# A change to a kernel

A Trainium2 kernel in Tile. Each change is traced through the code before it is run; then its result is given, and at the end why.

## The inputs

From the reference program:

~~~python
D_MODEL = 1024
BATCH = 1
SEQ = 512
DEPTH = 1
MOBA_HEADS = 8
MOBA_HEAD_DIM = 64
MOBA_WIDTH = MOBA_HEADS * MOBA_HEAD_DIM
MOBA_BLOCK = 256
MOBA_TOPK = 3
MOBA_QCHUNK = 128
HGRN_HEADS = 4
HGRN_KDIM = 128
HGRN_VDIM = 128
HGRN_WIDTH = HGRN_HEADS * HGRN_VDIM
HGRN_CHUNK = 64
LOG_DECAY_MASK = -1e4
EXP_CLIP = 30.0
REL_BUCKETS = 32
REL_MAX_DIST = 2048
PLE_DIM = 256
RMS_EPS = 1e-6
NEG_INF = -1e30
IN_COLS = (MOBA_WIDTH,) * 4 + (HGRN_HEADS * HGRN_KDIM,) * 2 + (HGRN_WIDTH,) * 2 + (D_MODEL,) * 2
IN_WIDTH = sum(IN_COLS)
kernel_name = 'hybrid_moba_hgrn2_gated_merge'
_drawn_inputs = setup_inputs
def setup_inputs(seed: int = 0) -> dict:
    key = jax.random.key(seed)
    ks = jax.random.split(key, 14)
    f32 = jnp.float32
    nrm = lambda k, shp: jax.random.normal(k, shp, f32)
    return {
        'x': nrm(ks[0], (BATCH, SEQ, D_MODEL)),
        'p': nrm(ks[1], (DEPTH, BATCH, SEQ, PLE_DIM)),
        'norm_gain': 1.0 + 0.05 * nrm(ks[2], (DEPTH, D_MODEL)),
        'w_in': nrm(ks[3], (DEPTH, D_MODEL, IN_WIDTH)) * D_MODEL ** -0.5,
        'q_norm_gain': 1.0 + 0.05 * nrm(ks[4], (DEPTH, MOBA_HEAD_DIM)),
        'k_norm_gain': 1.0 + 0.05 * nrm(ks[5], (DEPTH, MOBA_HEAD_DIM)),
        'rel_bias': 0.5 * nrm(ks[6], (REL_BUCKETS, MOBA_HEADS)),
        'hgrn_lb_logits': 0.1 * nrm(ks[7], (DEPTH, HGRN_HEADS * HGRN_KDIM)),
        'hgrn_out_gain': 1.0 + 0.05 * nrm(ks[8], (DEPTH, HGRN_WIDTH)),
        'w_up_a': nrm(ks[9], (DEPTH, MOBA_WIDTH, D_MODEL)) * MOBA_WIDTH ** -0.5,
        'w_up_b': nrm(ks[10], (DEPTH, HGRN_WIDTH, D_MODEL)) * HGRN_WIDTH ** -0.5,
        'w_out': nrm(ks[11], (DEPTH, D_MODEL, D_MODEL)) * D_MODEL ** -0.5,
        'w_ple': nrm(ks[12], (DEPTH, PLE_DIM, D_MODEL)) * PLE_DIM ** -0.5,
        'w_ple_gate': nrm(ks[13], (DEPTH, D_MODEL, D_MODEL)) * D_MODEL ** -0.5,
    }
def setup_inputs(seed=0):
    import zlib
    import numpy as np
    out = dict(_drawn_inputs(seed))
    spreads = {}
    factors = {'q_norm_gain': 8.0, 'k_norm_gain': 8.0, 'rel_bias': 3.077, 'hgrn_out_gain': 4.29}
    for name, (base, spread) in spreads.items():
        noise = np.random.default_rng([zlib.crc32(name.encode()), seed]).standard_normal(out[name].shape)
        drawn = base * np.exp(spread * noise) if base else spread * noise
        out[name] = jnp.asarray(drawn.astype(out[name].dtype))
    for name, factor in factors.items():
        out[name] = (out[name] * factor).astype(out[name].dtype)
    return out
~~~

## The kernel

This version passes the check below.

~~~python
import math
from contextlib import ExitStack
import numpy as np
import concourse.bass as bass
import concourse.tile as tile
from concourse import mybir
from concourse._compat import with_exitstack
from concourse.masks import make_identity
F32 = mybir.dt.float32
R = mybir.dt.float32r
I32 = mybir.dt.int32
AF = mybir.ActivationFunctionType
OP = mybir.AluOpType
AX = mybir.AxisListType
S = 512
D = 1024
KD = D // 128
NT = S // 128
HEADS = 8
HPAIRS = 4
GH = 4
PLE = 256
EPS = 1e-6
NEG = -1e30
LEVELS = (16, 8, 4, 2, 1)
STEPS = ((0, 1, 2), (3,))
PACE = (20.0, 21.0)
HP = 2.5
H0 = 8.0
HOP = 10.0
BESIDE = 30.0
LD = 2
LATE = 3
EARLY = (2, 3, 4, 5)
WARM = 9
XN = (0.6,) * 7 + (2.0, 0.6)
ORDER = [("bg", 0), ("ag", 0), ("bf", 1), ("bg", 1), ("ag", 1), ("gb", 0), ("bf", 2), ("gb", 1), ("gb", 2), ("bg", 2), ("ag", 2),
         ("gb", 3), ("bf", 3), ("gb", 4), ("gb", 5), ("bg", 3), ("ag", 3), ("ga", 0), ("ga", 1), ("gb", 6), ("gb", 7),
         ("ga", 4), ("ga", 2), ("ga", 3), ("ga", 5), ("ga", 6), ("ga", 7)] + [("ub", i) for i in range(KD)]
AHEAD = 150
FAR = 10
ENG = {mybir.EngineType.PE}
FIRST = {mybir.EngineType.Activation, mybir.EngineType.DVE, mybir.EngineType.SP}
NSMALL = 18
@with_exitstack
def hybrid_layer_kernel(
    ctx: ExitStack,
    tc: tile.TileContext,
    xT: bass.AP,
    xhead: bass.AP,
    pT: bass.AP,
    smalls: bass.AP,
    ed: bass.AP,
    masks: bass.AP,
    w_tok: bass.AP,
    w_tr: bass.AP,
    w_up: bass.AP,
    w_o: bass.AP,
    w_g: bass.AP,
    w_p: bass.AP,
    out: bass.AP,
):
    nc = tc.nc
    V, A, G, PE = nc.vector, nc.scalar, nc.gpsimd, nc.tensor
    cst = ctx.enter_context(tc.tile_pool(name="cst", bufs=1))
    sb = ctx.enter_context(tc.tile_pool(name="sb", bufs=1))
    psum = ctx.enter_context(tc.tile_pool(name="psum", bufs=1, space=bass.MemoryType.PSUM))
    ctx.enter_context(tc.manual_schedule(engines=ENG))
    scratch = ctx.enter_context(tc.tile_pool(name="scratch", bufs=2, space=bass.MemoryType.DRAM))
    BUFS = {"w": 2, "wh": 3, "wl": 3, "A": 16, "X": 16, "YB": 8, "H": 12, "T": 3, "Q": 4, "KT": 2, "SG": 4, "VV": 4, "s32": 1, "st": 1, "N": 1, "ps": 8}
    def unit(tag, name, dt=F32, shape=(128, 512)):
        return sb.tile(list(shape), dt, tag=tag, bufs=BUFS[tag], name=name)
    def bank(tag, name):
        return psum.tile([128, 512], F32, tag=tag, bufs={"mm": 3, "g": 2, "a": 3}[tag], name=name)
    now = [0.0]
    sides = []
    done = set()
    def spawn(gen, after=0.0):
        sides.append([now[0] + after, gen])
    def run_due():
        again = True
        while again:
            again = False
            for s_ in list(sides):
                w = s_[0]
                if callable(w):
                    if not w():
                        continue
                elif w > now[0]:
                    continue
                again = True
                try:
                    y = next(s_[1])
                    s_[0] = y if callable(y) else now[0] + y
                except StopIteration:
                    sides.remove(s_)
    def tick(us):
        now[0] += us
        run_due()
    def cost(us):
        now[0] += us
    def in_order(inst):
        tc.stamp_issue_order_token(inst.ins, "side")
    dense = []
    def held(inst):
        tc.add_manual_dep(inst.ins, dense[-1].ins.name,
                          mybir.DependencyInfo(mybir.DependencyClass.NoSync, mybir.DependencyReason.SCHED_ONLY))
        return inst
    def held_from(us, insts, until=None):
        def later():
            for inst in insts if until not in done else []:
                held(inst)
            yield 0.0
        spawn(later(), us)
    def drain(name):
        while name not in done:
            tick(0.5)
    sm = cst.tile([128, NSMALL], F32, name="sm")
    mkf = cst.tile([128, 32 + 32 * len(LEVELS)], F32, name="mkf")
    xr = []
    def load_x(k0, k1):
        for k in range(k0, k1):
            t = unit("H", f"xr{k}")
            nc.sync.dma_start(t, xT[k])
            xr.append(t)
    pb = cst.tile([128, 9, 512], F32, name="pb")
    xfirst = pb[:, 0, 0:272]
    raw0 = unit("w", "wf0", shape=(128, 2, 512))
    A.preload_act_table_set("natural_log_exp_and_others")
    with tc.high_priority():
        nc.scalar.dma_start(sm, smalls)
    warm = bank("g", "warm")
    one = nc.const_aps.tensor(1.0, (128, 128), F32)
    for i in range(WARM):
        PE.matmul(warm[:, 0:128], one, one, start=True, stop=True)
    epsc = cst.tile([128, 1], F32, name="epsc")
    V.memset(epsc, EPS)
    onec = cst.tile([128, 1], F32, name="onec")
    V.memset(onec, 1.0)
    ident = cst.tile([128, 128], F32, name="ident")
    make_identity(nc, ident)
    sc = cst.tile([128, NT, 128], F32, name="sc")
    G.memset(sc, 0.0)
    gain = sm[:, 0:8]
    kgain = sm[:, 9:10]
    ogain = sm[:, 10:14]
    lbl = sm[:, 14:18]
    eye = mkf[:, 0:32]
    mk = mkf[:, 32:].bitcast(I32).rearrange("p (l t) -> p l t", l=len(LEVELS))
    qgain = cst.tile([128, 1], F32, name="qgain")
    lb = cst.tile([128, 6, GH], F32, name="lb")
    lbv, ln1mlb = lb[:, 3], lb[:, 5]
    def lower_bound():
        V.tensor_scalar(qgain, sm[:, 8:9], 0.125, None, op0=OP.mult)
        V.tensor_copy(lb[:, 0], lbl)
        V.tensor_sub(lb[:, 1], lbl, lb[:, 0])
        A.activation(lb[:, 1], lb[:, 1], AF.Exp)
        V.reciprocal(lb[:, 2], lb[:, 1])
        V.tensor_mul(lb[:, 2], lb[:, 1], lb[:, 2])
        V.tensor_sub(lb[:, 3], lb[:, 2], lb[:, 2])
        V.tensor_scalar(lb[:, 4], lb[:, 3], -1.0, 1.0, op0=OP.mult, op1=OP.add)
        A.activation(lb[:, 5], lb[:, 4], AF.Ln)
    def split(hi, lo, src):
        A.activation(hi, src, AF.Copy)
        V.tensor_tensor(lo, src, hi.bitcast(F32), op=OP.subtract)
    def scale_split(hi, lo, src, g):
        A.activation(hi, src, AF.Copy, scale=g)
        V.scalar_tensor_tensor(lo, src, g, hi.bitcast(F32), op0=OP.mult, op1=OP.subtract)
    wseq, wraw, wtile, wpos = [], [], [], [0]
    late = []
    def w_sequence():
        wseq.extend((w_tok[g, kp], 2, 512) for g, kp in ((2, 0), (3, 0), (2, 1), (2, 2), (2, 3), (3, 1), (3, 2), (3, 3)))
        wseq.extend([(w_tr[0], KD, 128), (w_tr[4], KD, 128)])
        wseq.extend((w_tok[g, kp], 2, 512) for g in (0, 1) for kp in range(4))
        for kind, i in ORDER:
            if kind == "bf":
                wseq.extend([(w_tr[i], KD, 128), (w_tr[4 + i], KD, 128)])
            elif kind == "ub":
                wseq.append((w_up[i, 1], 4, 128))
            else:
                wseq.append((w_tr[{"bg": 12, "ag": 8, "ga": 16, "gb": 24}[kind] + i], KD, 128))
        for n in range(KD):
            wseq.append((w_up[n, 0], 4, 128))
        late.append(len(wseq))
        for n in range(KD):
            wseq.append((w_o[n], KD, 128))
        for n in range(KD):
            wseq.append((w_g[n], KD, 128))
    w_sequence()
    def w_load(upto):
        while len(wraw) <= min(upto, len(wseq) - 1):
            ap, kn, cols = wseq[len(wraw)]
            if len(wraw) >= late[0] or len(wraw) in EARLY:
                raw = unit("VV", f"wf{len(wraw)}", shape=(128, 2, 512)).rearrange("p a b -> p (a b)").rearrange(
                    "p (k c) -> p k c", k=kn)
            else:
                raw = unit("w", f"wf{len(wraw)}", shape=(128, kn, cols))
            (G if len(wraw) >= FAR else nc.sync).dma_start(raw, ap)
            wraw.append(raw)
    def w_split(upto):
        while len(wtile) <= min(upto, len(wseq) - 1):
            i = len(wtile)
            w_load(i)
            ap, kn, cols = wseq[i]
            hi = unit("wh", f"wh{i}", R, (128, kn, cols))
            lo = unit("wl", f"wl{i}", R, (128, kn, cols))
            split(hi, lo, wraw[i])
            wtile.append((hi, lo))
    def weight(ap, ahead=LD):
        i = wpos[0]
        wpos[0] += 1
        assert wseq[i][0] is ap or str(wseq[i][0]) == str(ap), i
        w_load(i + ahead + (LATE if i + ahead + LATE >= late[0] else 0))
        w_split(i + ahead)
        return wtile[i]
    def mm3(ps, wh, wl, xh, xl, kn, us=0.227):
        n, tot = 0, 3 * kn
        for k in range(kn):
            for a, b in ((wh, xh), (wh, xl), (wl, xh)):
                dense.append(PE.matmul(ps, a[:, k, :], b[k], start=(n == 0), stop=(n == tot - 1)))
                n += 1
            tick(3 * us)
    def sigmoid(dst, src):
        A.activation(dst, src, AF.Exp, scale=-1.0)
        A.activation(dst, dst, AF.Ln, bias=onec[:, 0:1])
        A.activation(dst, dst, AF.Exp, scale=-1.0)
    def rsqrt(y, t, ms):
        A.activation(t, ms, AF.Ln, bias=epsc[:ms.shape[0], 0:1])
        A.activation(y, t, AF.Exp, scale=-0.5)
        V.scalar_tensor_tensor(t, ms, EPS, y, op0=OP.add, op1=OP.mult)
        V.tensor_tensor(t, t, y, op=OP.mult)
        V.tensor_scalar(t, t, -0.5, 1.5, op0=OP.mult, op1=OP.add)
        V.tensor_tensor(y, y, t, op=OP.mult)
    def token_sums(sq, tmp, scale):
        V.transpose(tmp, sq)
        part = sb.tile([128, 16], F32, tag="n16", bufs=2, name="npart")
        V.tensor_reduce(part, tmp.rearrange("p (j c) -> p j c", c=32), axis=AX.X, op=OP.add)
        quad = sb.tile([32, 16, 4], F32, tag="n64", bufs=2, name="nquad")
        for i in range(4):
            A.activation(quad[:, :, i], part[32 * i:32 * i + 32], AF.Copy, scale=scale)
        ms = sb.tile([32, 16], F32, tag="n16", bufs=2, name="nms")
        V.tensor_reduce(ms, quad, axis=AX.X, op=OP.add)
        return ms
    def token_factor(ms):
        y = sb.tile([32, 16], F32, tag="n16b", bufs=2, name="ny")
        t = sb.tile([32, 16], F32, tag="n16b", bufs=2, name="nt")
        rsqrt(y, t, ms)
        return y
    def token_spread(dst, y):
        wide = sb.tile([128, 16], F32, tag="n16", bufs=2, name="nwide")
        for i in range(4):
            A.activation(wide[32 * i:32 * i + 32], y, AF.Copy)
        V.transpose(dst, wide[:, :, None].to_broadcast([128, 16, 32]))
    wraw.append(raw0)
    with tc.high_priority():
        nc.sync.dma_start(xfirst, xhead)
        for i in range(2):
            nc.sync.dma_start(raw0[:, 0, 256 * i:256 * i + 256], wseq[0][0][:, 0, 256 * i:256 * i + 256])
        x0 = unit("H", "xr0")
        xr.append(x0)
        nc.sync.dma_start(x0[:, 256:512], xT[0][:, 256:512])
        raw1 = unit("w", "wf1", shape=(128, 2, 512))
        wraw.append(raw1)
        nc.sync.dma_start(raw1[:, 0], wseq[1][0][:, 0])
        load_x(1, 2)
        nc.sync.dma_start(raw0[:, 1], wseq[0][0][:, 1])
        nc.sync.dma_start(raw1[:, 1], wseq[1][0][:, 1])
        load_x(2, 3)
    gh, gl, xh, xl = [], [], [], []
    rt = cst.tile([128, NT], F32, name="rt")
    def x_gain(k0, k1):
        for k in range(k0, k1):
            h_ = unit("A", f"gh{k}", R)
            l_ = unit("A", f"gl{k}", R)
            scale_split(h_, l_, xr[k], gain[:, k:k + 1])
            gh.append(h_)
            gl.append(l_)
    def w_halves(i):
        hi = unit("wh", f"wh{i}", R, (128, 2, 512))
        lo = unit("wl", f"wl{i}", R, (128, 2, 512))
        wtile.append((hi, lo))
        for kk in range(2):
            if i == 0 and kk == 0:
                c0, c1 = slice(0, 256), slice(256, 512)
                V.tensor_copy(hi[:, 0, c0], raw0[:, 0, c0])
                yield
                A.activation(hi[:, 0, c1], raw0[:, 0, c1], AF.Copy)
                for c in (c0, c1):
                    V.tensor_tensor(lo[:, 0, c], raw0[:, 0, c], hi[:, 0, c].bitcast(F32), op=OP.subtract)
                yield
                continue
            A.activation(hi[:, kk], wraw[i][:, kk], AF.Copy)
            V.tensor_tensor(lo[:, kk], wraw[i][:, kk], hi[:, kk].bitcast(F32), op=OP.subtract)
            yield
    ssum = unit("H", "ssum")
    rstd = unit("H", "rstd")
    def x_square(k):
        if k == 0:
            A.activation(ssum, xr[0], AF.Square)
            return
        t = unit("H", f"xsq{k}")
        A.activation(t, xr[k], AF.Square)
        V.tensor_tensor(ssum, ssum, t, op=OP.add)
    def x_normalise(rstd):
        def scaled(k):
            if k < KD:
                V.scalar_tensor_tensor(xr[k], xr[k], gain[:, k:k + 1], rstd, op0=OP.mult, op1=OP.mult)
        scaled(0)
        scaled(1)
        yield XN[0]
        for k in range(KD):
            h_ = unit("X", f"xh{k}", R)
            l_ = unit("X", f"xl{k}", R)
            split(h_, l_, xr[k])
            xh.append(h_)
            xl.append(l_)
            scaled(k + 2)
            yield XN[k + 1]
        done.add("x")
    def proj_tr(i, name):
        ws = weight(w_tr[i])
        ps = bank("mm", name)
        mm3(ps, ws[0], ws[1], xh, xl, KD)
        return ps
    def prod_tok(banks, xh, xl, w, k, kk, t):
        wh, wl = w
        s_ = slice(t * 128, t * 128 + 128)
        for i, (a, b) in enumerate(((xh[k], wh), (xl[k], wh), (xh[k], wl))):
            dense.append(PE.matmul(banks[t], a[:, s_], b[:, kk, :], start=(k == 0 and i == 0), stop=(k == KD - 1 and i == 2)))
        tick(0.681)
    def tok_pair(banks, xh, xl, ws, kp, one_by_one=False):
        w2 = [weight(w) for w in ws]
        if one_by_one:
            order = [(k2, kk, t) for k2 in range(2) for t in range(NT) for kk in range(2)]
        else:
            order = [(k2, kk, t) for h2 in (0, 2) for t in (h2, h2 + 1) for k2 in range(2) for kk in range(2)]
        for k2, kk, t in order:
            prod_tok(banks, xh, xl, w2[k2], 2 * (kp + k2) + kk, kk, t)
    def proj_tok(g, name, xh, xl):
        banks = [bank("mm" if t else "a", f"{name}{t}") for t in range(NT)]
        for kp in (0, 2):
            tok_pair(banks, xh, xl, [w_tok[g, kp], w_tok[g, kp + 1]], kp, kp == 0 and name == "ak")
        return banks
    def proj_values(xh, xl):
        bi = [bank("mm" if t < 3 else "a", f"bi{t}") for t in range(NT)]
        av = [bank("a" if t < 2 else "g", f"av{t}") for t in range(NT)]
        start(0)
        wb, wa = weight(w_tok[2, 0], 0), weight(w_tok[3, 0], 0)
        wh, wl = wb
        c0, c1 = slice(0, 256), slice(256, 512)
        for a, b, c in ((xh, wh, c0), (xl, wh, c0), (xh, wh, c1), (xl, wh, c1), (xh, wl, c0), (xh, wl, c1)):
            for t in range(2):
                PE.matmul(bi[t][:, c], a[0][:, t * 128:t * 128 + 128], b[:, 0, c],
                          start=(a is xh and b is wh and c == c0), stop=False)
        tick(1.44)
        for t in (2, 3):
            prod_tok(bi, xh, xl, wb, 0, 0, t)
        for banks, w, k in ((av, wa, 0), (bi, wb, 1), (av, wa, 1)):
            for t in range(NT):
                prod_tok(banks, xh, xl, w, k, k, t)
        for kp in range(1, 4):
            start(kp)
            w = weight(w_tok[2, kp], 0)
            for kk, t in [(kk, t) for t in range(NT) for kk in range(2)] if kp == 3 else \
                    [(kk, t) for kk in range(2) for t in range(NT)]:
                prod_tok(bi, xh, xl, w, 2 * kp + kk, kk, t)
        return bi, av
    def proj_av(av, xh, xl):
        w = weight(w_tok[3, 1])
        for kk in range(2):
            for t in range(NT):
                prod_tok(av, xh, xl, w, 2 + kk, kk, t)
        tok_pair(av, xh, xl, [w_tok[3, 2], w_tok[3, 3]], 2)
    def values(banks, name, scale=None):
        v = []
        for t in range(NT):
            if t % 2 == 0:
                pair = unit("VV", f"{name}v{t}", shape=(128, 2, 512))
            v.append(pair[:, t % 2])
            A.activation(v[t], banks[t], AF.Copy, scale=1.0 if scale is None else scale[:, t:t + 1])
        return v
    def silu_block(i, name):
        ps = proj_tr(i, name)
        t = unit("SG", name + "s")
        sigmoid(t, ps)
        V.tensor_tensor(t, t, ps, op=OP.mult)
        done.add(name)
        return t
    hg = {}
    runs = [1000]
    def beside_attention():
        seen, until = runs[0], now[0] + BESIDE
        if seen < 1000:
            yield lambda: runs[0] > seen or now[0] >= until
    def hgrn_gates(h, F, Q):
        a = unit("H", f"ha{h}")
        A.activation(a, F, AF.Abs)
        A.activation(a, a, AF.Exp, scale=-1.0)
        A.activation(a, a, AF.Ln, bias=onec[:, 0:1])
        um = unit("H", f"hu{h}")
        in_order(V.tensor_scalar(um, F, -1.0, 30.0, op0=OP.mult, op1=OP.min))
        A.activation(um, um, AF.Exp)
        A.activation(um, um, AF.Ln, bias=onec[:, 0:1], scale=lbv[:, h:h + 1])
        V.scalar_tensor_tensor(a, F, 0.0, a, op0=OP.min, op1=OP.subtract)
        kb = unit("H", f"hk{h}")
        V.tensor_tensor(kb, a, F, op=OP.subtract)
        A.activation(kb, kb, AF.Exp, bias=ln1mlb[:, h:h + 1])
        V.tensor_tensor(a, a, um, op=OP.add)
        cum = um
        for c in range(NT):
            s_ = slice(c * 128, c * 128 + 128)
            V.tensor_tensor_scan(cum[:, s_], onec.to_broadcast([128, 128]), a[:, s_], 0.0, OP.mult, OP.add)
        q = a
        sigmoid(q, Q)
        V.tensor_tensor(q, q, Q, op=OP.mult)
        hg[h] = (kb, q, cum)
    def hgrn_intra(h):
        kb, q, cum = hg[h]
        def kq(b):
            x = unit("Q", f"hx{h}_{b}")
            n = S // (2 * b)
            def v(t, half):
                return t.rearrange("p (n two b) -> p n two b", two=2, b=b)[:, :, half, :]
            ref = v(cum, 0)[:, :, b - 1:b].to_broadcast([128, n, b])
            if b > 1:
                in_order(V.tensor_tensor(v(x, 0), ref, v(cum, 0), op=OP.subtract))
                V.tensor_tensor(v(x, 1), v(cum, 1), ref, op=OP.subtract)
                A.activation(x, x, AF.Exp)
                V.tensor_tensor(v(x, 0), v(kb, 0), v(x, 0), op=OP.mult)
            else:
                in_order(V.tensor_tensor(v(x, 1), v(cum, 1), v(cum, 0), op=OP.subtract))
                A.activation(v(x, 1), v(x, 1), AF.Exp)
                A.activation(v(x, 0), v(kb, 0), AF.Copy)
            V.tensor_tensor(v(x, 1), v(q, 1), v(x, 1), op=OP.mult)
            return x
        def queries(t, b):
            return t.rearrange("p (n two b) -> p n two b", two=2, b=b)[:, :, 1, :]
        def diag(dst, l, r, b=None):
            for c in range(NT):
                for g in range(4):
                    o = c * 128 + 32 * g
                    d, m = dst[32 * g:32 * g + 32, c, :], r[:, o:o + 32]
                    if b:
                        d, m = queries(d, b), queries(m, b)
                    PE.matmul(d, l[:, o:o + 32], m, start=True, stop=True)
            cost(0.25 if b else 0.4)
        s32 = unit("s32", f"s32{h}", shape=(128, NT, 32))
        def pred(li, src):
            def half(t):
                return t.rearrange("p c (n two b) -> p c n two b", two=2, b=LEVELS[li])[:, :, :, 1, :]
            V.copy_predicated(half(s32), half(mk[:, li, None, :].to_broadcast([128, NT, 32])), half(src))
        k64 = kq(64)
        yield HP
        k32 = kq(32)
        yield HP
        k1 = kq(1)
        yield HP
        k16 = kq(16)
        yield HP
        yield from beside_attention()
        lpb = bank("g", f"lpb{h}").rearrange("p (l c t) -> p l c t", l=4, c=NT)
        big = lpb[:, 2:4].rearrange("p l c t -> p (l c t)").rearrange("p (c t) -> p c t", c=NT)
        lpa = bank("g", f"lpa{h}").rearrange("p (l c t) -> p l c t", l=4, c=NT)
        for c in range(NT):
            for half in range(2):
                o, i = c * 128 + 32 * half, 64 * (c % 2) + 32 * half
                PE.matmul(big[i:i + 32, c // 2, :], k64[:, o:o + 32], k64[:, c * 128 + 64:c * 128 + 128],
                          start=True, stop=True)
        for c in range(NT):
            for half in range(2):
                o, i = c * 128 + 64 * half, 64 * (c % 2) + 32 * half
                PE.matmul(big[i:i + 32, 2 + c // 2, 0:32], k32[:, o:o + 32], k32[:, o + 32:o + 64], start=True, stop=True)
        cost(0.3)
        diag(lpb[:, 1], kb, q)
        diag(lpb[:, 0], k1, k1, 1)
        diag(lpa[:, 0], k16, k16, 16)
        V.tensor_tensor(s32, lpb[:, 1], eye[:, None, :].to_broadcast([128, NT, 32]), op=OP.mult)
        scv = sc.rearrange("p (i two) t -> p i two t", two=2)
        for par in range(2):
            i = 64 * par
            A.activation(scv[0:64, :, par, 64:128], big[i:i + 64, 0:2, :], AF.Copy)
            for half in range(2):
                j = 64 * half
                A.activation(scv[j:j + 32, :, par, j + 32:j + 64], big[i + 32 * half:i + 32 * half + 32, 2:4, 0:32], AF.Copy)
        pred(4, lpb[:, 0])
        yield HP
        nk = 3 * 128
        def turned_keys():
            kd = unit("KT", f"hkd{h}")
            cv = cum.rearrange("p (c t) -> p c t", c=NT)
            k3 = kd[:, :nk].rearrange("p (c t) -> p c t", c=3)
            V.tensor_tensor(k3, cv[:, 0:3, 127:128].to_broadcast([128, 3, 128]), cv[:, 0:3, :], op=OP.subtract)
            A.activation(kd[:, :nk], kd[:, :nk], AF.Exp)
            V.tensor_tensor(kd[:, :nk], kd[:, :nk], kb[:, :nk], op=OP.mult)
            kts = unit("KT", f"hkt{h}")
            V.transpose(kts[:, :nk].rearrange("p (b c k) -> p b c k", b=4, c=3),
                        kd[:, :nk].rearrange("p (c b k) -> p b c k", c=3, b=4))
            there = scratch.tile([128, 4, 96], F32, tag="turn", name=f"hkt{h}there")
            nc.sync.dma_start(there.rearrange("p b f -> p (b f)"), kts[:, :nk])
            for b in range(4):
                nc.sync.dma_start(kts[32 * b:32 * b + 32, :nk].rearrange("p (g f) -> p g f", g=4),
                                  there.rearrange("(g s) b f -> b s g f", g=4)[b])
            return kd, kts
        if h:
            kd, kts = turned_keys()
            yield HP
        ks = []
        for b in (8, 4, 2):
            ks.append(kq(b))
            yield HP
        if not h:
            kd, kts = turned_keys()
        yield 6.0 if h else 8.0
        A.activation(cum, cum, AF.Exp)
        V.tensor_tensor(q[:, 128:], q[:, 128:], cum[:, 128:], op=OP.mult)
        turned = A.activation(kd[:, :nk].rearrange("p (c g k) -> p g c k", c=3, g=4),
                              kts[:, :nk].rearrange("p (g c k) -> p g c k", g=4, c=3), AF.Copy)
        held(turned) if h == 0 else held_from(2.0, [turned], f"hds{h}")
        yield from beside_attention()
        for i, k_ in enumerate(ks):
            diag(lpa[:, 1 + i], k_, k_, LEVELS[1 + i])
        for i in range(4):
            pred(i, lpa[:, i])
        for g in range(4):
            s_ = slice(32 * g, 32 * g + 32)
            A.activation(sc[s_, :, s_], s32[s_], AF.Copy)
        hg[h] += (kd,)
    def hgrn_out(h, vb, sbg):
        kb, q, cum, kd = hg[h][:4]
        hv = slice(h * 128, h * 128 + 128)
        dsp = bank("g", f"hds{h}")
        done.add(f"hds{h}")
        for c in range(3):
            PE.matmul(dsp[:, c * 128:c * 128 + 128], kd[:, c * 128:c * 128 + 128], vb[c][:, hv],
                      start=True, stop=True)
        cost(0.65)
        st = unit("st", f"st{h}", shape=(128, 3, 128))
        V.tensor_copy(st[:, 0], dsp[:, 0:128])
        for c in (1, 2):
            e = c * 128 + 127
            V.scalar_tensor_tensor(st[:, c], st[:, c - 1], cum[:, e:e + 1], dsp[:, c * 128:c * 128 + 128],
                                   op0=OP.mult, op1=OP.add)
        yield HOP
        op_ = bank("g", f"hop{h}")
        for c in range(NT):
            s_ = slice(c * 128, c * 128 + 128)
            PE.matmul(op_[:, s_], vb[c][:, hv], sc[:, c, :], start=True, stop=(c == 0))
            if c:
                PE.matmul(op_[:, s_], st[:, c - 1], q[:, s_], start=False, stop=True)
        cost(1.5)
        o = unit("YB", f"ho{h}")
        y = unit("N", f"hy{h}")
        A.activation(o, op_, AF.Square)
        gated = f"bg{h}" in done
        if gated:
            V.scalar_tensor_tensor(sbg[h], op_, ogain[:, h:h + 1], sbg[h], op0=OP.mult, op1=OP.mult)
        token_spread(y, token_factor(token_sums(o, y, 1.0 / 128)))
        if gated:
            V.tensor_tensor(sbg[h], sbg[h], y, op=OP.mult)
        else:
            V.scalar_tensor_tensor(o, op_, ogain[:, h:h + 1], y, op0=OP.mult, op1=OP.mult)
        hg[h] += (None if gated else o,)
    def hgrn_gated(h, sbg, res):
        yield lambda: f"bg{h}" in done and (h == 0 or f"yb{h - 1}" in done)
        sb_, o = sbg[h], hg[h][4]
        if o is not None:
            V.tensor_tensor(sb_, sb_, o, op=OP.mult)
        h_ = unit("YB", f"ybh{h}", R)
        l_ = unit("YB", f"ybl{h}", R)
        split(h_, l_, sb_)
        res.append((h_, l_))
        done.add(f"yb{h}")
    def hgrn_rest(h, vb, sbg, res):
        yield from hgrn_out(h, vb, sbg)
        yield from hgrn_gated(h, sbg, res)
    def recurrence(vb, sbg, res):
        for h in range(GH):
            yield lambda: h in hg
            if h == 0:
                yield H0
            yield from hgrn_intra(h)
            spawn(hgrn_rest(h, vb, sbg, res))
            yield HP
    def qk_norm(name, banks, g, res):
        hs = [unit("A", f"{name}h{i}", R) for i in range(HPAIRS)]
        ls = [unit("A", f"{name}l{i}", R) for i in range(HPAIRS)]
        raws = []
        ss = cst.tile([128, NT, HEADS], F32, name=name + "ss")
        y = cst.tile([128, NT, HEADS], F32, name=name + "y")
        t_ = cst.tile([128, NT, HEADS], F32, name=name + "t")
        for t in range(NT):
            raw = pb[:, (0 if name == "q" else 4) + t]
            with tc.high_priority(offset=AHEAD):
                A.activation(raw, banks[t], AF.Copy)
            sq = pb[:, ((8, 4, 5) if name == "q" else (8, 0, 1))[t % 3]]
            A.activation(sq, raw, AF.Square)
            V.tensor_reduce(ss[:, t], sq.rearrange("p (h d) -> p h d", h=HEADS), axis=AX.X, op=OP.add)
            raws.append(raw)
        V.tensor_scalar(ss, ss, 1.0 / 64, None, op0=OP.mult)
        rsqrt(y, t_, ss)
        for t in range(NT):
            r3 = raws[t].rearrange("p (h d) -> p h d", h=HEADS)
            V.tensor_tensor(r3, r3, y[:, t, :, None].to_broadcast([128, HEADS, 64]), op=OP.mult)
        yield 14.0
        for i in range(HPAIRS):
            tp = bank("a", f"{name}tp{i}")
            for t in range(NT):
                PE.transpose(tp[:, t * 128:t * 128 + 128], raws[t][:, i * 128:i * 128 + 128], ident)
            cost(0.44)
            with tc.high_priority(offset=AHEAD):
                scale_split(hs[i], ls[i], tp, g)
            res.append((hs[i], ls[i]))
            yield 1.3
        done.add(name)
    def attention(qn, kn, va, sags, res):
        def place(qb, j):
            return {0: (j, 0), 1: (2, 256 * j), 2: (j, 128), 3: (j, 0)}[qb]
        def tiles(step):
            return 2 + (len(STEPS[step]) > 1)
        Z0, PT0 = (3, 2), (6, 4)
        def scores(hp, step):
            (qh, ql), (kh, kl) = qn[hp], kn[hp]
            nt = tiles(step)
            sps = [bank("a", f"s{hp}{step}{i}") for i in range(nt)]
            extra = bank("mm", f"s{hp}{step}x") if nt > 2 else None
            def where(qb, j):
                b_, o = place(qb, j)
                return (extra, 0) if (qb, j) == (1, 1) else (sps[b_], o)
            for qb in STEPS[step]:
                nk = 128 * (qb + 1)
                for i in range(3):
                    for j in range(2):
                        js = slice(64 * j, 64 * j + 64)
                        b_, o = where(qb, j)
                        PE.matmul(b_[:, o:o + nk], (qh, ql, qh)[i][js, qb * 128:qb * 128 + 128], (kh, kh, kl)[i][js, :nk],
                                  start=(i == 0), stop=(i == 2))
            cost(sum(3 * max(0.107, (qb + 1) * 0.0538) for qb in STEPS[step]))
            return where
        def softmax(hp, step, T, where):
            nt = tiles(step)
            z = pb[:, Z0[step]:Z0[step] + nt].rearrange("p t f -> p (t f)").rearrange("p (b t f) -> p b t f", b=4, t=nt)
            with tc.high_priority(offset=AHEAD):
                left = [sum(place(qb, j)[0] == b for qb in STEPS[step] for j in range(2)) for b in range(nt)]
                for qb, j in [(qb, j) for qb in STEPS[step] for j in range(2)]:
                    b_, o = place(qb, j)
                    nk = 128 * (qb + 1)
                    p_ = pb[:, b_, o:o + nk]
                    st = unit("ps", f"ps{hp}{qb}{j}", shape=(128, 4))
                    s_, so = where(qb, j)
                    in_order(V.tensor_tensor_reduce(p_, s_[:, so:so + nk], T[j][:, nk - 1::-1], -1.0, 3e38,
                                                    OP.add, OP.min, st[:, 0:1]))
                    A.activation(p_, p_, AF.Exp, bias=st[:, 0:1], scale=-1.0, accum_out=st[:, 1:2])
                    V.reciprocal(st[:, 2:3], st[:, 1:2])
                    A.activation(p_, p_, AF.Copy, scale=st[:, 2:3])
                    left[b_] -= 1
                    if left[b_] == 0:
                        V.transpose(z[:, :, b_, :].rearrange("p b (n c) -> p b n c", c=32),
                                    pb[:, b_].rearrange("p (n b c) -> p b n c", b=4, c=32))
            return z
        def sorted_groups(step, z):
            nt = tiles(step)
            pt = pb[:, PT0[step]:PT0[step] + nt].rearrange("p t f -> p (t f)").rearrange("p (a t f) -> p a t f", a=4, t=nt)
            with tc.high_priority(offset=AHEAD):
                for a in range(4):
                    for b in range(4):
                        nc.sync.dma_start(pt[32 * b:32 * b + 32, a], z[32 * a:32 * a + 32, b])
            return pt.rearrange("p a t (n c) -> p a (t n) c", c=32)
        def out_values(hp, pts):
            o = bank("mm", f"o{hp}")
            for step, pt in enumerate(pts):
                for qb in STEPS[step]:
                    qs = slice(qb * 128, qb * 128 + 128)
                    for kb in range(qb + 1):
                        for j in range(2):
                            h0 = hp * 128 + 64 * j
                            b_, o0 = place(qb, j)
                            PE.matmul(o[64 * j:64 * j + 64, qs], va[kb][:, h0:h0 + 64], pt[:, :, 4 * b_ + o0 // 128 + kb, :],
                                      start=(kb == 0), stop=(kb == qb))
            cost(1.5)
            sag = sags[hp]
            V.tensor_tensor(sag, o, sag, op=OP.mult)
            h_ = unit("A", f"yah{hp}", R)
            l_ = unit("A", f"yal{hp}", R)
            split(h_, l_, sag)
            res.append((h_, l_))
            done.add(f"ya{hp}")
        while not {"q", "k"} <= done:
            yield lambda: {"q", "k"} <= done
        yield 3.0
        runs[0] = 0
        NS = len(STEPS)
        steps = [(hp, i) for hp in range(HPAIRS) for i in range(NS)]
        T, pts = {}, {}
        for n in range(len(steps) + 1):
            if n >= 1:
                yield PACE[steps[n - 1][1]]
            if n < len(steps):
                hp, i = steps[n]
                if i == 0:
                    for j in range(2):
                        t = unit("T", f"bias{hp}{j}")
                        row = ed[2 * hp + j:2 * hp + j + 1, :]
                        held(nc.sync.dma_start(t, bass.AP(tensor=row.tensor, offset=row.offset,
                                                          ap=[[1, 128], [1, 512]])))
                        T[hp, j] = t
                where = scores(hp, i)
            if n >= 1 and steps[n - 1][1] == NS - 1:
                ho = steps[n - 1][0]
                while f"ag{ho}" not in done:
                    yield lambda: f"ag{ho}" in done
                out_values(ho, [pts.pop(n - NS + i_) for i_ in range(NS)])
            if n < len(steps):
                pts[n] = sorted_groups(i, softmax(hp, i, [T[hp, 0], T[hp, 1]], where))
            runs[0] += 1
        runs[0] += 1000
    def start(kp):
        if kp == 0:
            h_ = unit("A", "gh0", R)
            l_ = unit("A", "gl0", R)
            gh.append(h_)
            gl.append(l_)
            w0, w1 = w_halves(0), w_halves(1)
            next(w0)
            scale_split(h_[:, 0:256], l_[:, 0:256], xfirst[:, 0:256], xfirst[:, 256:257])
            next(w0)
            scale_split(h_[:, 256:512], l_[:, 256:512], xr[0][:, 256:512], gain[:, 0:1])
            t = unit("H", "xr3")
            V.memset(t[:, 0:1], 0.0)
            next(w1)
            nc.sync.dma_start(t, xT[3])
            xr.append(t)
            x_gain(1, 2)
            next(w0)
            w_load(2)
            load_x(4, 6)
            nc.sync.dma_start(x0[:, 0:256], xT[0][:, 0:256])
            next(w1)
            w_load(3)
            load_x(6, KD)
            x_gain(2, 3)
            w_split(2)
        elif kp == 1:
            x_gain(3, 4)
            x_square(0)
            x_square(1)
            x_gain(4, 5)
            w_load(4)
            w_split(3)
            x_square(2)
            x_gain(5, 6)
        elif kp == 2:
            x_square(3)
            x_gain(6, 7)
            w_load(5)
            w_split(4)
            x_square(4)
            x_gain(7, 8)
            x_square(5)
            x_square(6)
            x_square(7)
        else:
            ms = token_sums(ssum, unit("H", "xtr"), 1.0 / D)
            w_split(5)
            y = token_factor(ms)
            for i in range(4):
                A.activation(rt[32 * i:32 * i + 32], y.rearrange("p (c i) -> p c i", i=4)[:, :, i], AF.Copy)
            token_spread(rstd, y)
            w_split(6)
            nc.sync.dma_start(mkf[:, 0:32], masks[:, 0:32])
            nc.sync.dma_start(mkf[:, 32:], masks[:, 32:])
    ya, yb, qn, kn, sags, sbgs = [], [], [], [], [], []
    with tc.manual_schedule(engines=FIRST):
        bi, av = proj_values(gh, gl)
    vb = values(bi, "bi", rt)
    with tc.manual_schedule(engines={mybir.EngineType.DVE}):
        norm = x_normalise(rstd)
        spawn(norm, next(norm))
        proj_av(av, gh, gl)
        drain("x")
    va = values(av, "av", rt)
    lower_bound()
    spawn(recurrence(vb, sbgs, yb))
    def head(i):
        f_ = proj_tr(i, f"bf{i}")
        q_ = proj_tr(4 + i, f"bq{i}")
        hgrn_gates(i, f_, q_)
    head(0)
    spawn(qk_norm("q", proj_tok(0, "aq", xh, xl), qgain[:, 0:1], qn))
    spawn(qk_norm("k", proj_tok(1, "ak", xh, xl), kgain, kn))
    spawn(attention(qn, kn, va, sags, ya))
    def up(i, n, ys, name):
        ws = weight(w_up[n, i])
        ps = bank("mm", name)
        mm3(ps, ws[0], ws[1], [y[0] for y in ys], [y[1] for y in ys], 4)
        return ps
    sg = {}
    for kind, i in ORDER:
        if kind == "bf":
            head(i)
        elif kind == "bg":
            sbgs.append(silu_block(12 + i, f"bg{i}"))
        elif kind == "ag":
            sags.append(silu_block(8 + i, f"ag{i}"))
        elif kind == "ub":
            drain(f"yb{GH - 1}")
            ps = up(1, i, yb, f"ub{i}")
            V.tensor_tensor(sg["gb", i], ps, sg["gb", i], op=OP.mult)
        else:
            ps = proj_tr({"ga": 16, "gb": 24}[kind] + i, f"{kind}{i}")
            sg[kind, i] = unit("A" if kind == "ga" and i < 4 else "H", f"s{kind}{i}")
            sigmoid(sg[kind, i], ps)
    mh, ml = [], []
    for n in range(KD):
        ga, gb = sg["ga", n], sg["gb", n]
        drain(f"ya{HPAIRS - 1}")
        ps = up(0, n, ya, f"ua{n}")
        h_ = unit("YB", f"mh{n}", R)
        l_ = unit("A", f"ml{n}", R)
        with tc.high_priority(offset=AHEAD):
            V.tensor_tensor(ga, ps, ga, op=OP.mult)
            V.tensor_tensor(ga, ga, gb, op=OP.add)
            split(h_, l_, ga)
        mh.append(h_)
        ml.append(l_)
    hh, hl, hf = [], [], []
    for n in range(KD):
        ws = weight(w_o[n])
        xres = unit("T", f"xres{n}")
        nc.sync.dma_start(xres, xT[n])
        ps = bank("mm", f"h{n}")
        mm3(ps, ws[0], ws[1], mh, ml, KD)
        t = unit("H", f"hf{n}")
        V.tensor_tensor(t, ps, xres, op=OP.add)
        h_ = unit("X", f"hh{n}", R)
        l_ = unit("X", f"hl{n}", R)
        split(h_, l_, t)
        hh.append(h_)
        hl.append(l_)
        hf.append(t)
    ph, pl = [], []
    for k in range(2):
        t = unit("A", f"pf{k}")
        for i in range(2 - k):
            w = 256 * (1 + k)
            nc.sync.dma_start(t[:, w * i:w * i + w], pT[:, k, w * i:w * i + w])
        h_ = unit("A", f"ph{k}", R)
        l_ = unit("A", f"pl{k}", R)
        split(h_, l_, t)
        ph.append(h_)
        pl.append(l_)
    for n in range(KD):
        if n % 2 == 0:
            pw = pb[:, n // 2].rearrange("p (a b c) -> p a b c", a=2, b=2)
            nc.sync.dma_start(pw, w_p[n // 2])
            pwh = unit("SG", f"pwh{n}", R, (128, 2, 2, 128))
            pwl = unit("T", f"pwl{n}", R, (128, 2, 2, 128))
            split(pwh, pwl, pw)
        ws = weight(w_g[n])
        pe = bank("a", f"pe{n}")
        parts = 1 if n < KD - 1 else 2
        w = 512 // parts
        for i in range(parts):
            s_ = slice(i * w, i * w + w)
            def ple():
                mm3(pe[:, s_], pwh[:, n % 2], pwl[:, n % 2], [a[:, s_] for a in ph], [a[:, s_] for a in pl], 2)
            last = i == 1
            if not last:
                ple()
            ps = bank("mm", f"g{n}_{i}")
            mm3(ps[:, :w], ws[0], ws[1], [a[:, s_] for a in hh], [a[:, s_] for a in hl], KD)
            if last:
                ple()
            t = unit("Q", f"sg{n}_{i}")
            A.activation(t[:, :w], ps[:, :w], AF.Sigmoid)
            V.tensor_tensor(t[:, :w], t[:, :w], pe[:, s_], op=OP.mult)
            V.tensor_tensor(t[:, :w], t[:, :w], hf[n][:, s_], op=OP.add)
            nc.sync.dma_start(out[n][:, s_], t[:, :w])
def _blocks(w, kn):
    n = w.shape[1] // 128
    return w.reshape(kn, 128, n, 128).transpose(2, 1, 0, 3)
def _bucket(n):
    if n < 16:
        return n
    return min(31, 16 + int(math.log(n / 16) / math.log(128) * 16))
def kernel(**inputs):
    import numpy as _np
    import concourse.bacc as _bacc
    import concourse.tile as _tile
    from concourse import mybir as _mybir
    from concourse.bass_utils import run_bass_kernel_spmd as _run
    g = {n: _np.asarray(a) for n, a in inputs.items()}
    w_in = g["w_in"][0]
    col = lambda i: w_in[:, 512 * i:512 * i + 512]
    tok = _np.stack([col(i).reshape(4, 2, 128, 512).transpose(0, 2, 1, 3) for i in (0, 1, 6, 2)])
    tr = _blocks(_np.concatenate([col(5), col(4), col(3), col(7), w_in[:, 4096:]], axis=1), KD)
    up = _np.stack([_blocks(g["w_up_a"][0], 4), _blocks(g["w_up_b"][0], 4)], axis=1)
    wple = _blocks(g["w_ple"][0], 2).reshape(4, 2, 128, 2, 128).transpose(0, 2, 1, 3, 4)
    fm = lambda v: v.reshape(-1, 128).T
    smalls = _np.concatenate([
        fm(g["norm_gain"][0]),
        _np.concatenate([g["q_norm_gain"][0]] * 2)[:, None],
        _np.concatenate([g["k_norm_gain"][0]] * 2)[:, None],
        fm(g["hgrn_out_gain"][0]), fm(g["hgrn_lb_logits"][0])], axis=1)
    ed = _np.full((HEADS, 640), NEG, _np.float32)
    ed[:, 127:639] = g["rel_bias"].T[:, [_bucket(r) for r in range(512)]]
    i32 = _np.arange(32)
    mk = _np.zeros((128, len(LEVELS), 32), _np.float32)
    for li, b in enumerate(LEVELS):
        l = b.bit_length() - 1
        m = (((i32[:, None] >> l) ^ (i32[None, :] >> l)) == 1) & (i32[None, :] > i32[:, None])
        mk[:, li, :] = _np.tile(m, (4, 1))
    eye = _np.tile(_np.eye(32, dtype=_np.float32), (4, 1))
    ins = [
        ("xT", g["x"][0].T.reshape(KD, 128, S)),
        ("xhead", _np.concatenate([g["x"][0, :256, :128].T, _np.repeat(g["norm_gain"][0, :128, None], 16, axis=1)], axis=1)),
        ("pT", g["p"][0, 0].T.reshape(2, 128, S).transpose(1, 0, 2)),
        ("smalls", smalls), ("ed", ed),
        ("masks", _np.concatenate([eye, mk.reshape(128, -1)], axis=1)),
        ("w_tok", tok), ("w_tr", tr), ("w_up", up), ("w_o", _blocks(g["w_out"][0], KD)),
        ("w_g", _blocks(g["w_ple_gate"][0], KD)), ("w_p", wple),
    ]
    nc = _bacc.Bacc("TRN2", target_bir_lowering=False, num_devices=1)
    arrays, args = {}, []
    for name, a in ins:
        a = _np.ascontiguousarray(a)
        arrays[f"in_{name}_dram"] = a
        args.append(nc.dram_tensor(f"in_{name}_dram", a.shape, _mybir.dt.from_np(a.dtype), kind="ExternalInput").ap())
    args.append(nc.dram_tensor("out_0_dram", (KD, 128, S), F32, kind="ExternalOutput").ap())
    with _tile.TileContext(nc, schedule_with_timeline_sim=True) as tc:
        hybrid_layer_kernel(tc, *args)
    r = _run(nc, [arrays], core_ids=[0])
    got = _np.asarray(r.results[0]["out_0_dram"]).reshape(1, D, S)
    return _np.ascontiguousarray(got.transpose(0, 2, 1))
~~~

## The check

Each version is built for the chip and then run in the instruction-level simulator with its race detector on. The run must end, and the outputs must be finite and agree with the reference within bounds. A version can fail by a data race, a semaphore race, a deadlock, NaN or inf, wrong values, a read of memory that it has not written, or a refusal by the build. The simulator fills memory that was never written with NaN and refuses most reads of bytes that still belong to an earlier tile. Tile gives a tile its slot at its first write; tiles of one tag take their slots in the order in which the code first writes them, while other ready work may be reordered; a deadlock over slots is found when the kernel is built. The race detector takes semaphore waits and drains, with what follows from them, as order. Queue order serves between TensorE's matmuls and transposes, except in the row-tile case below; on another engine it does not order a compute instruction's write after an earlier compute instruction's read, whatever the distance. It also counts as data races, when nothing orders them, two engines on one PSUM bank and 32-partition quadrant, reads included; two matmuls from different row tiles of one tiling mode into one bank and quadrant; and two Pool instructions in which different Q7 cores both read or both write the same 16 partitions, the cores being counted from each operand's start partition. A wait on an engine's compute instruction covers its earlier compute instructions. Most reads of SBUF or PSUM bytes last written under another tensor's name are refused, padding included.

## Change 1, to the kernel above

~~~diff
--- before.py
+++ after.py
@@ -24,7 +24,7 @@
 NEG = -1e30
 LEVELS = (16, 8, 4, 2, 1)
 STEPS = ((0, 1, 2), (3,))
-PACE = (20.0, 21.0)
+PACE = (21.0, 21.0)
 HP = 2.5
 H0 = 8.0
 HOP = 10.0
@@ -387,6 +387,7 @@
         done.add(name)
         return t
     hg = {}
+    hops = []
     runs = [1000]
     def beside_attention():
         seen, until = runs[0], now[0] + BESIDE
@@ -458,6 +459,8 @@
         k16 = kq(16)
         yield HP
         yield from beside_attention()
+        while hops:
+            hops.pop()()
         lpb = bank("g", f"lpb{h}").rearrange("p (l c t) -> p l c t", l=4, c=NT)
         big = lpb[:, 2:4].rearrange("p l c t -> p (l c t)").rearrange("p (c t) -> p c t", c=NT)
         lpa = bank("g", f"lpa{h}").rearrange("p (l c t) -> p l c t", l=4, c=NT)
@@ -510,7 +513,7 @@
             yield HP
         if not h:
             kd, kts = turned_keys()
-        yield 6.0 if h else 8.0
+        yield 5.0 if h else 8.0
         A.activation(cum, cum, AF.Exp)
         V.tensor_tensor(q[:, 128:], q[:, 128:], cum[:, 128:], op=OP.mult)
         turned = A.activation(kd[:, :nk].rearrange("p (c g k) -> p g c k", c=3, g=4),
@@ -540,14 +543,22 @@
             e = c * 128 + 127
             V.scalar_tensor_tensor(st[:, c], st[:, c - 1], cum[:, e:e + 1], dsp[:, c * 128:c * 128 + 128],
                                    op0=OP.mult, op1=OP.add)
-        yield HOP
-        op_ = bank("g", f"hop{h}")
-        for c in range(NT):
-            s_ = slice(c * 128, c * 128 + 128)
-            PE.matmul(op_[:, s_], vb[c][:, hv], sc[:, c, :], start=True, stop=(c == 0))
-            if c:
-                PE.matmul(op_[:, s_], st[:, c - 1], q[:, s_], start=False, stop=True)
-        cost(1.5)
+        op_ = []
+        def products():
+            op_.append(bank("mm", f"hop{h}"))
+            for c in range(NT):
+                s_ = slice(c * 128, c * 128 + 128)
+                PE.matmul(op_[0][:, s_], vb[c][:, hv], sc[:, c, :], start=True, stop=(c == 0))
+                if c:
+                    PE.matmul(op_[0][:, s_], st[:, c - 1], q[:, s_], start=False, stop=True)
+            cost(1.5)
+        if h < GH - 1:
+            hops.append(products)
+            yield lambda: op_
+        else:
+            yield HOP
+            products()
+        op_ = op_[0]
         o = unit("YB", f"ho{h}")
         y = unit("N", f"hy{h}")
         A.activation(o, op_, AF.Square)
~~~

### Trace

1. Hunks in order.
- `PACE` 20 → 21 for step 0: trace-time placement of attention work.
- New list `hops`.
- `hgrn_intra`, after the first `beside_attention()`, pops and calls stored closures, before `lpb`/`lpa` (tag "g").
- The wait for h > 0 goes from 6.0 to 5.0.
- `hgrn_out`: `hop{h}` moves from tag "g" (2 banks) to "mm" (3 banks). For h < 3 its matmuls wait in `hops` until head h+1 pops them; head 3 keeps `HOP`.

2. Is the closure present when popped, and is `sc` still head h's? `spawn(hgrn_rest(...))` is due at once, `run_due` repeats while `again`, so `hops.append(products)` runs before `hgrn_intra(h+1)` passes its four `HP` waits. The pop precedes the `scv` copies that overwrite `sc`. `vb`, `hv`, `st`, `q` and `sc` are closure locals or shared tiles with the right contents. `st{h+1}` is written only after intra h+1. Data order closes.

3. Does the reader of `op_` get a tile? `yield lambda: op_` is truthy after `op_.append(...)`; `op_ = op_[0]` then binds the bank. `products` ran before that rebinding, and for h = 3 it is called directly first. Closed.

4. The open matter is lifetime. `q` of head h is tag "H" (12 slots), and `sbg[h]` is tag "SG" (4 slots). Both now live until the next head's pop. PE is under `manual_schedule`, so its order is the trace order. When is head 1's pop? Main-stream ticks are 0.681 each, 8 per projection.

5. Attention start. After `ak` come bg0, ag0 and bf1, which are 8+8+16 = 32 ticks. `qk_norm("k")` begins at tick 1, and its 14.0 is 21 ticks: tick 22. Each transpose step adds 1.3 = 2 ticks, so "k" is done at tick 30. `yield 3.0` is 5 ticks: tick 35. Let j count ticks from the start of bg1; attention n=0 is at j=3.
The main stream then ends: bg1 8, ag1 16, gb0 24, bf2 40, gb1 48, gb2 56, bg2 64, ag2 72, gb3 80, bf3 96, gb4 104, gb5 112, bg3 120, ag3 128.

6. n=1 comes 21/0.681 → 31 ticks later: j=34. Intra(1) begins at j=1, makes four `kq` by about j=13, reaches `beside_attention` near j=17 with `seen`=1, and resumes at j=34 when `runs` becomes 2. So `products(0)` is at j=34. Costs after attention's yield: 1.5 + 0.3 + 0.4 + 0.25 + 0.25 = 2.7.

7. n=2 is due 21 − 2.7 = 18.3 after that, which is 27 ticks (18.39): j=61. Intra(1) meanwhile takes five waits of 2.5 (4 ticks each, 13.62), then `yield 5.0`: due at 18.62, just past tick 27. Attention therefore runs first at j=61. It adds 1.128 for scores and 1.5 for `out_values(0)` and makes `runs`=3. The recurrence is now due in the same `run_due`, but its second `beside_attention` records `seen`=3 and waits for n=3 (limit 30.0 not met).

8. n=3: 21/0.681 → 31 ticks, j=92. There `diag` for `ks` costs 0.75, `hgrn_rest(1)` starts, the `hds1` products cost 0.65, and `products(1)` is stored. Intra(2) begins at j≈95 and reaches its first `beside_attention` at j≈111 with `seen`=4. n=4 is due (21 − 1.4)/0.681 = 28.8 → 29 ticks: j=121. `products(1)` is issued only there, after attention's own matmuls of n=4. Under the old code it came 10.0 after j=92, at about j=107.

9. Tag "H" since head 0: ha/hu/hk0 (3), head 1 (6), gb0 (7), head 2 (10), gb1, gb2 (12), gb3 (13), head 3 (16), gb4 (17), gb5 (18). `x_normalise` and its splits are traced before these, so the 12 slots empty. At gb5, head 0's three are released; `kb` and `cum` of head 1 are releasable after j=92. Still live: q1, three of head 2 (intra(2) unfinished), three of head 3, gb0–gb4. That is 1+3+3+5 = 12. So `sigmoid(sg[kind, i], ps)` for gb5 has no slot until q1 is released, which needs `products(1)`. The gb5 "mm" bank stays held.

10. Tag "SG": bg0 and ag0 are released. At bg3 the four slots hold bg1 (needs `ybh1`, hence `products(1)`), ag1 (needs `out_values(1)`, issued at n=4), bg2 and ag2. So bg3's first `sigmoid` write waits, and its "mm" bank is held too. The same holds for ag3.

11. Is there still an "mm" bank when n=4 begins? At j=121 the first matmuls of ag3 (from j=120) are already issued, so the three "mm" banks are gb5, bg3 and ag3. `scores(2, 0)` first wants `extra = bank("mm", ...)` for (1,1). PE order after it: `out_values(1)`, then `products(1)`. gb5 needs `products(1)`; bg3 needs the release of ag1 by `out_values(1)`; ag3 comes after bg3 in SG. All three sit on PE behind `s20x`, which needs one of these banks. The cycle closes: PE waits for a bank, and every bank waits for later PE work.

12. Does the old placement break this cycle? With `hop1` near j=107 q1 is freed, gb5 is evacuated, `s20x` takes its bank, `o1` can follow, ag1 frees an SG slot and bg3 proceeds. Only the postponement closes the ring. Moving ACT or DVE work does not help, since the missing item is a PE instruction in manual order.

13. Remaining: bank collisions. `hop{h}` owns a whole "mm" bank, its matmuls use full 128-row operands, and the readers Square and `scalar_tensor_tensor` are ordered by Tile. The first matmul of each column range has `start=True`, and its accumulation finishes before the next range starts, so the Trainium skill's PSUM warning about `first_mm` clearing bits of the bank does no harm. Operand kinds are unchanged.

14. Weighing: data order, `sc` reuse and closure binding hold. The slot ring among "H", "SG" and "mm" at attention step n=4 follows from tick counts. The narrow points are j=61 (18.39 against 18.62) and j=121 (one tick after ag3 starts), so an arithmetic slip could undo it. Forecast: the build finds a deadlock over slots.

Verdict before the run: it deadlocks (chance of passing: 14 in 100).

### Result

The version deadlocked.

~~~text
DeadlockException: Deadlock detected!
Tile wf64_3832 (needed by I-3833, InstDMACopy from kernel.py::198) is waiting for a slot of tag 'VV' of pool 'sb' (bufs=4); all of that tag's slots are held by avv0_532, avv2_535, biv0_393, biv2_396.
Tile sgb5_2376 (needed by I-2377, InstActivation from kernel.py::224) is waiting for a slot of tag 'H' of pool 'sb' (bufs=12); all of that tag's slots are held by ha1_1331, ha2_1783, ha3_2272, hk2_1792, hk3_2281, hu2_1787, hu3_2276, sgb0_1554, sgb1_1847, sgb2_1888, sgb3_2099, sgb4_2335.
Tile hx2_8_2690 (needed by I-2692, InstTensorTensor from kernel.py::428) is waiting for a slot of tag 'Q' of pool 'sb' (bufs=4); all of that tag's slots are held by hx2_16_2355, hx2_1_2327, hx2_32_2309, hx2_64_2263.
Tile hkd3_3427 (needed by I-3428, InstTensorTensor from kernel.py::495) is waiting for a slot of tag 'KT' of pool 'sb' (bufs=2); all of that tag's slots are held by hkd2_2654, hkt2_2658.
Tile bg3s_2411 (needed by I-2412, InstActivation from kernel.py::224) is waiting for a slot of tag 'SG' of pool 'sb' (bufs=4); all of that tag's slots are held by ag1s_1518, ag2s_2063, bg1s_1476, bg2s_2027.
Tile s20x_2433 (needed by I-2441, InstMatmult from kernel.py::646) is waiting for a slot of tag 'mm' of pool 'psum' (bufs=3); all of that tag's slots are held by ag3_2422, bg3_2386, gb5_2345.
Tile wh40_2682 (needed by I-2684, InstActivation from kernel.py::164) is waiting for a slot of tag 'wh' of pool 'sb' (bufs=3); all of that tag's slots are held by wh37_2341, wh38_2382, wh39_2418.
Tile wf42_2768 (needed by I-2769, InstDMACopy from kernel.py::198) is waiting for a slot of tag 'w' of pool 'sb' (bufs=2); all of that tag's slots are held by wf40_2680, wf41_2727.
If the tiles on a line above must be live at the same time, raise bufs= for their tag or give some of them another tag.
  line 940, in kernel: with _tile.TileContext(nc, schedule_with_timeline_sim=True) as tc:
~~~

## Trying a fix

Step 11 found this ring: `s20x` lacks an "mm" bank, held by `ag3`, `bg3` and `gb5`; `ha1` keeps "H", `bg1s` and `ag1s` keep "SG". A repair must issue `products(1)` ahead of `s20x`, so the pop belongs before the attention wait.

~~~diff
--- before.py
+++ after.py
@@ -459,7 +459,7 @@
         k16 = kq(16)
         yield HP
-        yield from beside_attention()
         while hops:
             hops.pop()()
+        yield from beside_attention()
         lpb = bank("g", f"lpb{h}").rearrange("p (l c t) -> p l c t", l=4, c=NT)
         big = lpb[:, 2:4].rearrange("p l c t -> p (l c t)").rearrange("p (c t) -> p c t", c=NT)
~~~

Head h+1 now pops after four `HP` waits, about 20 ticks after `hds{h}`, still before the `sc` copies. At n=1 only 1.2 follows attention's yield: 19.8, 30 ticks, against 28 for the recurrence, so head 1 finishes at n=2 and `products(1)` comes near j=84, before gb5. The "mm" bank for `hop3` beside ga7, which needs q3, is the main new risk; two other banks should be free. Passing is likely. Chance of passing: 79 in 100.

The patched version passed the check.

The run confirms that popping before the attention wait removes the ring; the patched version was not run on a chip. It cures the fault and keeps `hops`, the "mm" bank and both new waits, none tested alone. It gives up placing the products after the attention step, directly before `lpb`. "A repair must issue `products(1)` ahead of `s20x`" is too strong: the message also offers raising `bufs=`, which was not tried. "About 20 ticks after `hds{h}`" holds for h = 1 and 2 only: `products(0)` must wait for head 1's gates and comes near j=16, some 55 ticks after `hds0`.

## Why change 1 failed

The deciding rule, from the code and the message: an instruction on an engine kept in trace order must not wait for a slot whose release, directly or through other slots, needs an instruction placed later on that engine. Before the change, `hop{h}` followed a timed wait, `HOP`, and needed no further attention step. After n=1 the recurrence took 20 + 9 = 29 ticks against attention's 30, so it resumed first at n=2, which put `hop1` ahead of gb5.

On a chip. The build stops while the instructions are being ordered, so no program exists and nothing reaches a chip.

The trace in hindsight. Steps 7 to 11 decided it: the 27-tick count against 28, then the holders of "H", "SG" and "mm".

Step 8 is false in "Under the old code it came 10.0 after j=92, at about j=107". With `PACE[1]` 21.0 and 1.2 of costs, the recurrence passed at n=2, near j=61 (the cost of the old `hop0` fell before attention, which therefore began at j=1), and `hop1` came 15 ticks later, near j=76. Step 12 repeats the slip in "With `hop1` near j=107", and its "Only the postponement closes the ring" omits the missed attention step.

The first result settles the doubt in step 14 over the narrow points.

To carry over. When PE work is deferred to a later generator's resume on an engine in trace order, recount in whole ticks which coroutine resumes first, and check that the deferred reads release their SBUF slots before the next PSUM bank request that depends on them.
